# A change to a kernel

A Trainium2 kernel in raw Bass. Each change is traced through the code before it is run; then its result is given, and at the end why.

## The inputs

From the reference program:

~~~python
D_MODEL = 1024
BATCH = 1
SEQ = 512
DEPTH = 1
CHUNK = 64
N_MEM = 256
EPS = 1e-6
NEG_INF = -1e30
N_NORMS = 6
BRANCH_DIM = D_MODEL // 2
N_BRANCH = 3
HEAD_DIM = 64
A_Q_HEADS = BRANCH_DIM // HEAD_DIM
A_KV_HEADS = 2
A_GROUP = A_Q_HEADS // A_KV_HEADS
A_Q_DIM = A_Q_HEADS * HEAD_DIM
A_KV_DIM = A_KV_HEADS * HEAD_DIM
WINDOW = 128
WINDOW_CHUNKS = WINDOW // CHUNK
ATT_BLOCK = 128
SGU_CHUNK = 128
SGU_GROUPS = 4
SGU_DIM = BRANCH_DIM
SGU_GROUP_DIM = SGU_DIM // SGU_GROUPS
POOL_WINDOWS = (2, 4, 8, 16)
POOL_GROUPS = 4
POOL_DIM = BRANCH_DIM
POOL_GROUP_DIM = POOL_DIM // POOL_GROUPS
IN_SIZES = (A_Q_DIM, A_KV_DIM, A_KV_DIM, SGU_DIM, SGU_DIM, POOL_DIM, N_BRANCH * D_MODEL)
IN_DIM = A_Q_DIM + 2 * A_KV_DIM + 2 * SGU_DIM + POOL_DIM + N_BRANCH * D_MODEL
MEM_HEADS = 4
MEM_HEAD_DIM = 128
MEM_DIM = MEM_HEADS * MEM_HEAD_DIM
D_FF = 4 * D_MODEL
MLA_HEADS = 8
MLA_Q_RANK = 384
MLA_KV_RANK = 256
MLA_NOPE_DIM = 64
MLA_ROPE_DIM = 32
MLA_V_DIM = 64
FOX_HEADS = 8
def setup_inputs(seed=0):
    out = dict(first_inputs(seed))
    for name, value in second_inputs(seed + 1).items():
        if name != "x":
            out[name + "_2"] = value
    return out
def setup_inputs(seed=0):
    import zlib
    import numpy as np
    out = dict(_drawn_inputs(seed))
    spreads = {}
    factors = {'attn_sinks': 8.0,
     'b_ada_2': 8.0,
     'norm1_g_2': 8.0,
     'mla_qa_g_2': 8.0,
     'mla_kva_g_2': 8.0,
     'w_uq_2': 4.902,
     'mla_q_g_2': 8.0,
     'mla_k_g_2': 8.0,
     'fox_q_g_2': 8.0,
     'fox_k_g_2': 8.0,
     'b_f_2': 4.184,
     'norm2_g_2': 8.0}
    for name, (base, spread) in spreads.items():
        noise = np.random.default_rng([zlib.crc32(name.encode()), seed]).standard_normal(out[name].shape)
        drawn = base * np.exp(spread * noise) if base else spread * noise
        out[name] = __import__('jax').numpy.asarray(drawn.astype(out[name].dtype))
    for name, factor in factors.items():
        out[name] = (out[name] * factor).astype(out[name].dtype)
    return out
~~~

## The kernel

This version passes the check below. Parts that the changes do not touch are left out, as marked.

~~~python
import math
from contextlib import ExitStack
import numpy as np
import concourse.bass as bass
from concourse import mybir
F32 = mybir.dt.float32
U32 = mybir.dt.uint32
I32 = mybir.dt.int32
ALU = mybir.AluOpType
ACT = mybir.ActivationFunctionType
AX_X = mybir.AxisListType.X
ds = bass.ds
P = 128
SEQ = 512
NT = SEQ // P
D = 1024
KB = D // P
N_MEM = 256
EPS = 1e-6
FAR = 1e30
FF_BLOCKS = 32
CH = 1024
RING = 4
TOPK = 16
HEADS = 8
N_KEYS = 128
QK = 96
ROPE_HALF = 16
POOL_PAD = 16
UG = 4
ROWS_PER_TILE = HEADS * TOPK
PER_HEAD = TOPK // UG
AHEAD = 14
W_RING = 24
QUERY_GROUPS = 2 * (HEADS - 1)
COLS = {}
_at = 0
for _name, _n in (("c", 8), ("g0", 8), ("g1", 8), ("g2", 8), ("g3", 8), ("g4", 8), ("g5", 8),
                  ("g_mem", 8), ("pool_scale", 4), ("qa_g", 3), ("kva_g", 2), ("norm1_g", 8)):
    COLS[_name] = slice(_at, _at + _n)
    _at += _n
N_COLS = _at
ROWS = {}
_at = 0
for _name, _n in (("sinks", 8), ("b_f", 8), ("mla_q_g", QK), ("mla_k_g", QK), ("fox_q_g", 64), ("fox_k_g", 64)):
    ROWS[_name] = slice(_at, _at + _n)
    _at += _n
N_ROWS = _at
CST = {"ident": slice(0, 128), "mask_band": slice(128, 384), "mask_causal": slice(384, 896),
       "iota16": slice(896, 912), "inv_freq": slice(912, 928)}
N_CST = 928
STREAM = (("sgu_v", 4), ("pool_c", 4), ("sgu_u", 4), ("kv_mem_k", 4), ("kv_mem_v", 4), ("v_attn", 1), ("q_attn", 4), ("k_attn", 1), ("gate0", 8), ("branch0", 4), ("gate1", 8), ("branch1", 4), ("gate2", 8), ("branch2", 4),
          ("out", 8), ("q_mem", 4), ("o_mem", 4), ("up", 32), ("down", 32),
          ("cq_ckv", 5), ("misc", 1), ("fox_q", 4), ("fox_k", 4), ("fox_v", 4), ("ukv", 2), ("uq", 3), ("o2", 8), ("pq", 16))
N_CHUNKS = sum(n for _, n in STREAM)
LIN_MOD_COLS = 27 + 8 + 48 + 8 + 4 + 8 + 32 + 8 + 1
MAGIC = 12582912.0
TWO_PI_A = 6.28125
TWO_PI_B = 0.0019350051879882812
TWO_PI_C = 2 * math.pi - TWO_PI_A - TWO_PI_B
class Steps:
    def __init__(self, eng, own):
        self.eng, self.own, self.count, self.loop = eng, own, {}, None
    def value(self, sem):
        n = self.count.get(sem.name, 0)
        if self.loop is not None and sem.name in self.loop[1]:
            reg, per, base = self.loop
            return reg * per[sem.name] + n
        return n
    def tell(self, ins, sem, by=1):
        self.count[sem.name] = self.count.get(sem.name, 0) + by
        ins.then_inc(sem, by)
    def __call__(self, ins, sem=None):
        sem = self.own if sem is None else sem
        self.tell(ins, sem)
        self.eng.wait_ge(sem, self.value(sem))
    def enter(self, reg, per):
        self.loop = (reg, {s.name: k for s, k in per}, dict(self.count))
    def leave(self, iterations):
        _, per, base = self.loop
        for name, k in per.items():
            assert self.count[name] - base.get(name, 0) == k, (name, self.count[name], base.get(name, 0), k)
            self.count[name] = base.get(name, 0) + k * iterations
        self.loop = None
# ... lines 85 to 102 left out
def build(nc, T, out):
    plan = attention_plan()
    with ExitStack() as ctx:
        def sb(name, shape, dt=F32):
            return ctx.enter_context(nc.sbuf_tensor(name, shape, dt))
        def sem(name):
            return ctx.enter_context(nc.semaphore(name))
        main = sb("main", [P, 4 * 4096 + 20480])
        def region(lo, *shape):
            n = int(np.prod(shape))
            v = main[:, lo:lo + n]
            if len(shape) == 2:
                return v.rearrange("p (a b) -> p a b", a=shape[0])
            if len(shape) == 3:
                return v.rearrange("p (a b c) -> p a b c", a=shape[0], b=shape[1])
            return v
        X0, H0, Z0, S0, A0 = 0, 4096, 8192, 12288, 16384
# ... lines 120 to 152 left out
        q_tok = region(H0, NT, HEADS, QK)
        cqT = region(A0 + 4096, 5, SEQ)
        fqT = region(A0 + 8192, 4, SEQ)
        fkT = region(A0 + 10240, 4, SEQ)
        f_row = region(A0 + 12288, HEADS, SEQ)
        v_mla = region(A0 + 16384, NT, 512)
        v_fox = region(A0 + 18432, NT, 512)
        fq_tok = region(Z0, NT, 512)
        fk_tok = region(Z0 + 2048, NT, 512)
        sq_tok = region(S0, NT, HEADS * QK)
        rope_tmp = region(S0 + 3072, 1024)
        oT = region(H0, KB, SEQ)
        u_rows = region(A0, 2 * UG, D)
        v_rows = region(A0 + 8192, 2 * UG, D)
        x_tok = region(A0 + 16384, NT, D)
        h2_tok = region(S0, NT, D)
        h2T = region(Z0, KB, SEQ)
        qpT = region(X0, 2 * HEADS, SEQ)
        ring = sb("ring", [P, RING, CH])
        ada_ring = sb("ada_ring", [P, 2, CH])
        sub_keys = ada_ring[:, :, :].rearrange("p a b -> p (a b)").rearrange("p (k n) -> p k n", n=N_KEYS)
        mod = sb("mod", [P, 6, D])
        scores = [mod[:, 0:2, :].rearrange("p a b -> p (a b)"), ring[:, 0:2, :].rearrange("p a b -> p (a b)")]
        onehot = sb("onehot", [P, 2 * TOPK * TOPK])
        cols = sb("cols", [P, N_COLS])
        rows = sb("rows", [P, N_ROWS])
# ... lines 179 to 190 left out
        sink_e = sb("sink_e", [P, 2, HEADS])
        ident = cst[:, CST["ident"]]
        cand = cst[:, CST["mask_band"]]
        small = sb("small", [P, 580])
        def sm(lo, n):
            return small[:, lo:lo + n]
# ... lines 197 to 207 left out
        fq_col = sm(548, 32).rearrange("p (t h) -> p t h", t=NT)
        pos_i = sb("pos_i", [P, NT], I32)
        f_cum = diag[0:HEADS, :, :].rearrange("p a b -> p (a b)")
        f_log = mod[0:HEADS, 0, 0:512]
        psum = [ctx.enter_context(nc.psum_tensor(f"bank{i}", [P, 512], F32)) for i in range(8)]
        names = ("consts_in cols_in rows_in x_in mem_in sgu_in ada_b_in pos_in sub_in sel_in gn2_in "
                 "w_used lin_ready lin_evacuated sq_ready sumsq_ready std_ready diag_ready rbc_ready h_ready mem_ready "
                 "ones_ready acc_zero sig_c x_ready silu_ready v_sq_ready vstd_ready vs_ready wsp_ready yb_ready pooled_ready "
                 "pads_zero merged_ready hid_ready ada_used mod_ready cqn_ready "
                 "s_ready neg_ready p_ready pt_ready pt_copied av_done o_normed ot_ready ot_copied sink_arg sink_exp "
                 "fl_arg fl_exp fl_ready f_cum_ready trig_arg trig_ready gain_ready tok_sq tok_ss tok_std tok_ready "
                 "h2_sq h2_std h2_ready x2_ready sc_ready sc_copied top_arg top_exp "
                 "u_used gl_ready w_ready dg_ready v_used y_ready y_added stored "
                 "pe_own act_own dve_own pool_own").split()
        S = {n: sem(n) for n in names}
        w_landed = [sem(f"w_landed{i}") for i in range(RING)]
        ada_landed = [sem(f"ada_landed{i}") for i in range(2)]
        u_landed = [sem(f"u_landed{i}") for i in range(2 * UG)]
        v_landed = [sem(f"v_landed{i}") for i in range(2 * UG)]
        idx = sb("idx", [P, NT, ROWS_PER_TILE], U32)
        gate_w = sb("gate_w", [P, 2, ROWS_PER_TILE])
        top_v = sm(0, 2 * TOPK)
        top_i = sb("top_i", [P, 2 * TOPK], U32)
        top_if = sm(32, 2 * TOPK)
        best_v = sm(64, TOPK)
        best_i = sb("best_i", [P, TOPK], U32)
        best_hi = sb("best_hi", [P, 2 * TOPK], U32)
        best_f = sm(80, 2 * TOPK)
        e_f = sm(112, 2 * TOPK)
        gsum = sm(144, 2)
        dots = sm(146, 2 * UG).rearrange("p (a b) -> p a b", a=2)
        gl = sm(154, 2 * UG).rearrange("p (a b) -> p a b", a=2)
        wts = sm(162, W_RING * UG).rearrange("p (a b) -> p a b", a=W_RING)
        wdiag = diag
        block = ctx.enter_context(nc.Block())
        @block.sync
        def _(sp):
            w = T["w_stream"]
            sp.dma_start(cols[:, :], T["cols"]).then_inc(S["cols_in"], 16)
            for s in range(RING):
                sp.dma_start(ring[:, s, :], w[s]).then_inc(w_landed[s], 16)
            n = N_CHUNKS // RING
            with sp.Fori(1, n) as i:
                for s in range(RING):
                    sp.wait_ge(S["w_used"], i * RING + (s - RING + 1))
                    sp.dma_start(ring[:, s, :], w[ds(i * RING + s, 1)].rearrange("a p n -> p (a n)")).then_inc(w_landed[s], 16)
            for c in range(n * RING, N_CHUNKS):
                sp.wait_ge(S["w_used"], c - RING + 1)
                sp.dma_start(ring[:, c % RING, :], w[c]).then_inc(w_landed[c % RING], 16)
            for t in range(NT):
                sp.wait_ge(S["y_added"], t + 1)
                sp.dma_start(out[t * P:(t + 1) * P, :], x_tok[:, t, :]).then_inc(S["stored"], 16)
            sp.wait_ge(S["stored"], 16 * NT)
        @block.gpsimd
        def _(gp):
            gp.memset(ones[:, :], 1.0).then_inc(S["ones_ready"], 1)
            gp.memset(eps[:, :], EPS).then_inc(S["ones_ready"], 1)
            gp.memset(mod[:, :, :].rearrange("p a b -> p (a b)"), 0.0).then_inc(S["acc_zero"], 1)
            gp.dma_start(memT, T["memT"]).then_inc(S["mem_in"], 16)
            gp.dma_start(inv_cnt, T["inv_cnt"].to_broadcast([P, 4 * SEQ]).rearrange("p (a b) -> p a b", a=4)).then_inc(S["sgu_in"], 16)
            gp.dma_start(region(Z0 + 2048, 1024), T["sgu_rows"].to_broadcast([P, 1024])).then_inc(S["sgu_in"], 16)
            gp.dma_start(w_pool, T["w_pool"]).then_inc(S["sgu_in"], 16)
            gp.dma_start(w_spT, T["w_spT"]).then_inc(S["sgu_in"], 16)
            gp.dma_start(rows[:, :], T["rows"].to_broadcast([P, N_ROWS])).then_inc(S["rows_in"], 16)
            gp.dma_start(pos_i[:, :], T["positions"]).then_inc(S["pos_in"], 16)
            gp.wait_ge(S["acc_zero"], 1)
            gp.dma_start(mod[0:1, :, :].rearrange("p a b -> p (a b)"), T["b_ada"]).then_inc(S["ada_b_in"], 16)
            for p in range(48):
                if p >= 2:
                    gp.wait_ge(S["ada_used"], p - 1)
                k, s = p // 6, p % 6
                gp.dma_start(ada_ring[:, p % 2, :], T["w_ada"][k * P:(k + 1) * P, s * D:(s + 1) * D]).then_inc(ada_landed[p % 2], 16)
            gp.wait_ge(S["ada_used"], 48)
            gp.dma_start(sub_keys, T["sub_keys"]).then_inc(S["sub_in"], 16)
            gp.wait_ge(S["lin_evacuated"], LIN_MOD_COLS)
            gp.dma_start(sel, T["sel"]).then_inc(S["sel_in"], 16)
            gp.wait_ge(S["f_cum_ready"], 1)
            gp.dma_start(mod[:, 0, :], T["norm2_g"].to_broadcast([P, D])).then_inc(S["gn2_in"], 16)
            def gather(rows_buf, table, slot, t, j, landed):
                gp.indirect_dma_start(rows_buf[:, slot, :], None, table,
                                      bass.IndirectOffsetOnAxis(ap=idx[:, t, j:j + 1], axis=0)).then_inc(landed[slot], 16)
            n_groups = NT * ROWS_PER_TILE // UG
            per_tile = ROWS_PER_TILE // UG
            for g in range(n_groups + AHEAD + 1):
                if g < n_groups:
                    t, j0 = g // per_tile, g % per_tile * UG
                    if g % PER_HEAD == 0:
                        gp.wait_ge(S["top_arg"], g // PER_HEAD + 1)
                        if g == 0:
                            gp.wait_ge(S["x2_ready"], 2 * NT)
                    for s in range(UG):
                        if g >= 2:
                            gp.wait_ge(S["u_used"], UG * (g - 2) + s + 1)
                        gather(u_rows, T["peer_u"], g % 2 * UG + s, t, j0 + s, u_landed)
                q = g - (AHEAD + 1)
                if q >= 0:
                    t, j0 = q // per_tile, q % per_tile * UG
                    for s in range(UG):
                        if q >= 2:
                            gp.wait_ge(S["v_used"], UG * (q - 2) + s + 1)
                        gather(v_rows, T["peer_v"], q % 2 * UG + s, t, j0 + s, v_landed)
        @block.tensor
        def _(pe):
            st = Steps(pe, S["pe_own"])
            chunk = [0]
            release = [0]
            lin = [0]
            loop = [None]
            mm = pe.matmul
            def mmw(o, lhsT, rhs, **kw):
                ins = pe.matmul(o, lhsT, rhs, **kw)
                if release[0]:
                    ins.then_inc(S["w_used"], release[0])
                    release[0] = 0
                return ins
            def take():
                c = chunk[0]
                chunk[0] += 1
                v = 16 * (c // RING + 1)
                if loop[0] is not None:
                    v = loop[0][0] * (16 * (loop[0][1] // RING)) + v
                pe.wait_ge(w_landed[c % RING], v)
                return ring[:, c % RING, :]
            def bank():
                n = lin[0] - 3
                if loop[0] is not None:
                    pe.wait_ge(S["lin_evacuated"], loop[0][0] * loop[0][2] + n)
                elif n > 0:
                    pe.wait_ge(S["lin_evacuated"], n)
                lin[0] += 1
                return psum[(lin[0] - 1) % 4]
            def results(ins, n=1):
                ins.then_inc(S["lin_ready"], n)
            def loops(n, chunks, outs, body):
                assert chunks % RING == 0 and outs % 4 == 0 and lin[0] >= 4 and release[0] == 1
                c0, l0 = chunk[0], lin[0]
                with pe.Fori(0, n) as i:
                    loop[0] = (i, chunks, outs)
                    body()
                    loop[0] = None
                assert chunk[0] == c0 + chunks and lin[0] == l0 + outs and release[0] == 1
                chunk[0], lin[0] = c0 + n * chunks, l0 + n * outs
            def linear_fm(src, n_chunks, kb=KB, width=SEQ, first_wait=None):
                for c in range(n_chunks):
                    w = take()
                    for m in range(KB // kb):
                        b = bank()
                        for k in range(kb):
                            if first_wait is not None and c == 0 and m == 0:
                                first_wait(k)
                            last = mmw(b[:, 0:width], w[:, (m * kb + k) * P:(m * kb + k + 1) * P], src[:, k, 0:width],
                                      start=k == 0, stop=k == kb - 1)
                        results(last)
                    release[0] += 1
            def linear_tok(src, n_chunks, width, tiles=NT, kb=KB, first_wait=None):
                banks = [bank() for _ in range(tiles)]
                for c in range(n_chunks):
                    w = take()
                    for kk in range(kb // n_chunks):
                        k = c * (kb // n_chunks) + kk
                        if first_wait is not None:
                            first_wait(k)
                        for t in range(tiles):
# ... lines 371 to 375 left out
            sq_seen = [0]
            def norm(nb, tiles=NT, first=0):
                for k in range(nb):
                    sq_seen[0] += 1
                    pe.wait_ge(S["sq_ready"], sq_seen[0])
                    for t in range(tiles):
                        last = mm(psum[6][:, t:t + 1], sqT[:, first + k, t * P:(t + 1) * P], ones[:, 0:1],
                                  start=k == 0 and t == 0, stop=k == nb - 1, skip_group_check=True)
                last.then_inc(S["sumsq_ready"], 1)
                norms[0] += 1
                pe.wait_ge(S["diag_ready"], norms[0])
                mm(psum[7][:, 0:tiles * P], ones[:, :], diag[:, 0:tiles, :], start=True, stop=True).then_inc(S["rbc_ready"], 1)
            h_seen = [0]
            def h_block(k):
                pe.wait_ge(S["h_ready"], h_seen[0] + k + 1)
            def attend(kind, q_of, k_of, v_of):
# ... lines 392 to 395 left out
                for i in range(n + 6):
                    if i < n:
# ... lines 398 to 401 left out
                        b0, nk = x["blocks"][0], len(x["blocks"]) * P
                        mm(psum[3 + u % 3][:, 0:nk], q_of(x), k_of(x, b0 * P, nk), start=True, stop=True).then_inc(S["s_ready"], 1)
                    if 2 <= i <= n + 1:
                        x = units[i - 2]
# ... lines 406 to 487 left out
            def down():
                for m in range(4):
                    b = bank()
                    for q in range(4):
                        w = take()
                        for k in range(KB):
                            last = mmw(b[:, :], w[:, k * P:(k + 1) * P], hid[:, q * KB + k, :],
                                      start=q == 0 and k == 0, stop=q == 3 and k == KB - 1)
                        release[0] += 1
                    results(last)
# ... lines 498 to 518 left out
            pe.wait_ge(S["cqn_ready"], 5)
            def linear_latent(first, nb, width):
                ws = []
                for half in range(2):
                    banks = [bank() for _ in range(NT)]
                    for k in range(nb):
                        if half == 0:
                            ws.append(take())
                        for t in range(NT):
                            last = mmw(banks[t][:, 0:width], cqT[:, first + k, t * P:(t + 1) * P],
                                       ws[k][:, half * width:(half + 1) * width], start=k == 0, stop=k == nb - 1)
                    results(last, NT)
                release[0] += nb
# ... lines 532 to 545 left out
            def latent_heads(src):
                for h in range(HEADS):
                    b = bank()
                    for t in range(NT):
                        last = pe.transpose(b[0:QK, t * P:(t + 1) * P], src[:, t, h, :], ident)
                    results(last)
# ... lines 552 to 572 left out
            for t in range(NT):
                for half in range(2):
                    b = bank()
                    for j in range(4):
                        last = pe.transpose(b[:, j * P:(j + 1) * P], xT[:, half * 4 + j, t * P:(t + 1) * P], ident)
                    results(last)
            linear_tok(oT, 4, 512)
            linear_tok(oT, 4, 512)
            for t in range(NT):
                pe.wait_ge(S["h2_ready"], t + 1)
                for half in range(2):
                    b = bank()
                    for j in range(4):
                        last = pe.transpose(b[:, j * P:(j + 1) * P], h2_tok[:, t, (half * 4 + j) * P:(half * 4 + j + 1) * P], ident)
                    results(last)
            pe.wait_ge(S["lin_evacuated"], lin[0])
            pe.wait_ge(S["sub_in"], 16)
            def key_scores(n):
                t, h = n // HEADS, n % HEADS
                if n >= 2:
                    pe.wait_ge(S["sc_copied"], n - 1)
                for p in range(2):
                    last = mm(psum[4 + n % 2][:, p * P:(p + 1) * P], qpT[:, 2 * h + p, t * P:(t + 1) * P],
                              sub_keys[:, 2 * h + p, :], start=True, stop=True)
                last.then_inc(S["sc_ready"], 1)
            def group(t, reg, q, first=False, last_group=False):
                y = [psum[(6, 0)[t % 2] + half] for half in range(2)]
                for s in range(UG):
                    n = t * per_tile + q
                    v = 16 * (n // 2 + 1)
                    dg = n * UG + s + 1
                    if reg is not None:
                        v = reg * 16 + v
                        dg = reg * (2 * UG) + dg
                    pe.wait_ge(v_landed[q % 2 * UG + s], v)
                    pe.wait_ge(S["dg_ready"], dg)
                    for half in range(2):
                        ins = mm(y[half][:, :], wdiag[:, s, :], v_rows[:, q % 2 * UG + s, half * 512:(half + 1) * 512],
                                 start=first and s == 0, stop=last_group and s == UG - 1)
                    ins.then_inc(S["v_used"], 1)
            per_tile = ROWS_PER_TILE // UG
            for h in range(HEADS):
                linear_fm(h2T, 2)
                pe.wait_ge(S["lin_evacuated"], lin[0])
                key_scores(h)
            for t in range(NT):
                if t + 1 < NT:
                    for h in range(HEADS):
                        key_scores(HEADS * (t + 1) + h)
                if t >= 2:
                    pe.wait_ge(S["y_added"], t - 1)
                group(t, None, 0, first=True)
                group(t, None, 1)
                with pe.Fori(0, per_tile // 2 - 2) as i:
                    group(t, i, 2)
                    group(t, i, 3)
                group(t, None, per_tile - 2)
                group(t, None, per_tile - 1, last_group=True)
        @block.scalar
        def _(ac):
            st = Steps(ac, S["act_own"])
            lin = [0]
            loop = [None]
            def ready(n=1):
                lin[0] += n
                v = lin[0]
                if loop[0] is not None:
                    v = loop[0][0] * loop[0][1] + v
                ac.wait_ge(S["lin_ready"], v)
                return psum[(lin[0] - 1) % 4]
            def evac(dst, func=ACT.Copy, width=512, rows_=P, src=None, **kw):
                b = ready()
                s = b[0:rows_, 0:width] if src is None else src(b)
                ac.activation(dst, s, func, **kw).then_inc(S["lin_evacuated"], 1)
            def squares(src_of, nb, width=SEQ, wait=None):
                for k in range(nb):
                    if wait is not None:
                        wait(k)
                    ac.activation(sqT[:, k, 0:width], src_of(k), ACT.Square).then_inc(S["sq_ready"], 1)
            norms = [0]
            def norm_std(width, tiles=NT):
                norms[0] += 1
                ac.wait_ge(S["sumsq_ready"], norms[0])
                ac.activation(std[:, 0:tiles], psum[6][:, 0:tiles], ACT.Sqrt, scale=1.0 / width, bias=eps[:, 0:1])\
                  .then_inc(S["std_ready"], 1)
# ... lines 658 to 674 left out
            ac.wait_ge(S["v_sq_ready"], NT)
            ac.activation(std[:, :], rstd[:, :], ACT.Sqrt, scale=1.0 / 512, bias=eps[:, 0:1]).then_inc(S["vstd_ready"], 1)
            for j in range(4):
                evac(kmT[:, j, :], width=N_MEM)
# ... lines 679 to 685 left out
            def attend(kind, dst):
# ... lines 687 to 689 left out
                for i in range(n + 6):
# ... lines 691 to 703 left out
                    if 2 <= i <= n + 1:
# ... lines 705 to 708 left out
                        if u >= 2:
                            ac.wait_ge(S["av_done"], u - 1)
                        ac.activation(probsT[:, u % 2, 0:nk], psum[6 + u % 2][:, 0:nk], ACT.Copy).then_inc(S["pt_copied"], 1)
                        if x["last"]:
                            tile_end[i + 3] = (x["g"], x["t"])
                    if i in tile_end:
                        g, t = tile_end[i]
                        ac.wait_ge(S["ot_ready"], g + 1)
                        ac.activation(dst[:, 0:4, t * P:(t + 1) * P],
                                      psum[2][:, :].rearrange("p (a b) -> p a b", a=4), ACT.Copy).then_inc(S["ot_copied"], 1)
                assert len(tile_end) == NT
            attend("band", yaT)
# ... lines 721 to 738 left out
            def z_evac(k):
                b = ready()
                ac.activation(sqT[:, k, :], b[:, :], ACT.Square).then_inc(S["sq_ready"], 1)
                ac.activation(zT[:, k, :], b[:, :], ACT.Copy).then_inc(S["lin_evacuated"], 1)
            def residual_norms(k):
                squares(lambda b: xT[:, b, :], KB, wait=lambda b: ac.wait_ge(S["x_ready"], KB * k + b + 1))
# ... lines 745 to 773 left out
            for k in range(5):
                b = ready()
                ac.activation(sqT[:, k, :], b[:, :], ACT.Square).then_inc(S["sq_ready"], 1)
                ac.activation(cqT[:, k, :], b[:, :], ACT.Copy).then_inc(S["lin_evacuated"], 1)
            for t in range(NT):
                evac(misc_tok[:, t, :], width=40)
            def tok(dst):
                for t in range(NT):
                    evac(dst[:, t, :])
            def tok_squares(n, src, width):
                if n >= 1:
                    ac.wait_ge(S["tok_ss"], n)
                flat = src.rearrange("p t n -> p (t n)") if n < 2 else src.rearrange("p t h d -> p (t h d)")
                ac.activation(sq_tok.rearrange("p t n -> p (t n)")[:, 0:NT * HEADS * width], flat, ACT.Square)\
                  .then_inc(S["tok_std"], 1)
            def tok_std(n, width):
                ac.wait_ge(S["tok_ss"], n + 1)
                ac.activation(r_tok, ss_tok, ACT.Sqrt, scale=1.0 / width, bias=eps[:, 0:1]).then_inc(S["tok_std"], 1)
            tok(fq_tok)
            norm_std(384)
            norm_std(256)
            tok(fk_tok)
            ac.wait_ge(S["fl_arg"], 1)
            ac.activation(fl_b, fl_b, ACT.Exp, scale=-1.0).then_inc(S["fl_exp"], 1)
            ac.wait_ge(S["fl_exp"], 1)
            ac.activation(fl_b, fl_b, ACT.Ln, bias=ones[:, 0:1]).then_inc(S["fl_exp"], 1)
# ... lines 800 to 840 left out
            for t in range(NT):
                ac.wait_ge(S["x2_ready"], NT + t + 1)
                ac.activation(h2_tok[:, t, :], x_tok[:, t, :], ACT.Square, accum_out=std[:, t:t + 1]).then_inc(S["h2_sq"], 1)
                ac.wait_ge(S["h2_sq"], t + 1)
                ac.activation(rstd[:, t:t + 1], std[:, t:t + 1], ACT.Sqrt, scale=1.0 / D, bias=eps[:, 0:1]).then_inc(S["h2_std"], 1)
            for t in range(NT):
                for half in range(2):
                    b = ready()
                    ac.activation(h2T[:, half * 4:half * 4 + 4, t * P:(t + 1) * P],
                                  b[:, :].rearrange("p (a b) -> p a b", a=4), ACT.Copy).then_inc(S["lin_evacuated"], 1)
            def key_scores(n):
                if n % HEADS == 0 and n >= 2 * HEADS:
                    ac.wait_ge(S["top_arg"], n - HEADS)
                h = n % HEADS
                ac.wait_ge(S["sc_ready"], n + 1)
                ac.activation(scores[n // HEADS % 2][:, 2 * h * P:2 * (h + 1) * P], psum[4 + n % 2][:, 0:2 * P], ACT.Copy)\
                  .then_inc(S["sc_copied"], 1)
            def gate_exp(n):
                ac.wait_ge(S["top_arg"], n + 1)
                t, h = n // HEADS, n % HEADS
                g = gate_w[:, t % 2, h * TOPK:(h + 1) * TOPK]
                ac.activation(g, g, ACT.Exp, accum_out=gsum[:, n % 2:n % 2 + 1]).then_inc(S["top_exp"], 1)
            n_groups = NT * ROWS_PER_TILE // UG
            per_tile = ROWS_PER_TILE // UG
            def group(n):
                if n < n_groups:
                    ac.wait_ge(S["u_used"], UG * (n + 1))
                    if n >= 2:
                        ac.wait_ge(S["w_ready"], n - 1)
                    ac.activation(gl[:, n % 2, :], dots[:, n % 2, :], ACT.Gelu_apprx_tanh).then_inc(S["gl_ready"], 1)
                    if n % PER_HEAD == 2 and n // PER_HEAD + 2 < NT * HEADS:
                        gate_exp(n // PER_HEAD + 2)
                m = n - AHEAD
                if m >= 0:
                    ac.wait_ge(S["w_ready"], m + 1)
                    for s in range(UG):
                        if m >= 1:
                            ac.wait_ge(S["v_used"], UG * (m - 1) + s + 1)
                        ac.activation(wdiag[:, s, :], ident, ACT.Copy, scale=wts[:, m % W_RING, s:s + 1]).then_inc(S["dg_ready"], 1)
            for h in range(HEADS):
                for p in range(2):
                    evac(qpT[:, 2 * h + p, :])
                key_scores(h)
                if h < 2:
                    gate_exp(h)
                if h >= 1:
                    group(2 * h - 2)
                    group(2 * h - 1)
            for n in range(QUERY_GROUPS, n_groups + AHEAD):
                if n % per_tile == AHEAD and n // per_tile + 1 < NT:
                    for h in range(HEADS):
                        key_scores(HEADS * (n // per_tile + 1) + h)
                group(n)
        @block.vector
        def _(ve):
            st = Steps(ve, S["dve_own"])
            norms = [0]
            def spread(n_tiles=NT):
                norms[0] += 1
                ve.wait_ge(S["std_ready"], norms[0])
                st(ve.reciprocal(rstd[:, 0:n_tiles], std[:, 0:n_tiles]))
                st(ve.tensor_tensor(diag[:, 0:n_tiles, :], ident.unsqueeze(1).to_broadcast([P, n_tiles, P]),
                                    rstd[:, 0:n_tiles].unsqueeze(2).to_broadcast([P, n_tiles, P]), ALU.mult), S["diag_ready"])
                ve.wait_ge(S["rbc_ready"], norms[0])
            def scale_blocks(dst, src, gain, nb, sem_, width=SEQ):
                for k in range(nb):
                    st(ve.scalar_tensor_tensor(dst[:, k, :], src[:, k, :], gain[:, k:k + 1], psum[7][:, 0:width],
                                               ALU.mult, ALU.mult), sem_)
            def residual(gain, evacuated):
                spread()
                ve.wait_ge(S["lin_evacuated"], evacuated)
                for k in range(KB):
                    st(ve.scalar_tensor_tensor(zT[:, k, :], zT[:, k, :], gain[:, k:k + 1], psum[7][:, :], ALU.mult, ALU.mult))
                    st(ve.tensor_tensor(xT[:, k, :], xT[:, k, :], zT[:, k, :], ALU.add), S["x_ready"])
# ... lines 915 to 1076 left out
            def head_norm(n, src, gain, dd):
                flat = src.rearrange("p t n -> p (t n)") if n < 2 else src.rearrange("p t h d -> p (t h d)")
                v = flat.rearrange("p (a d) -> p a d", d=dd)
                ve.wait_ge(S["tok_std"], 2 * n + 1)
                st(ve.reduce_sum(ss_tok, sq_tok.rearrange("p t n -> p (t n)")[:, 0:32 * dd].rearrange("p (a d) -> p a d", d=dd), axis=AX_X),
                   S["tok_ss"])
                ve.wait_ge(S["tok_std"], 2 * n + 2)
                st(ve.reciprocal(r_tok, r_tok))
                st(ve.tensor_tensor(v, v, r_tok.unsqueeze(2).to_broadcast([P, 32, dd]), ALU.mult))
                st(ve.tensor_tensor(v, v, rows[:, ROWS[gain]].unsqueeze(1).to_broadcast([P, 32, dd]), ALU.mult),
                   S["tok_ready"] if n < 2 else None)
# ... lines 1088 to 1090 left out
                def times(dst, a, trig):
                    for t in range(NT):
                        tr = trig.rearrange("p (t d) -> p t d", t=NT)[:, t, :].unsqueeze(1).to_broadcast([P, HEADS, ROPE_HALF])
                        st(ve.tensor_tensor(dst[:, t, :, :], a[:, t, :, :], tr, ALU.mult))
# ... lines 1095 to 1117 left out
            for half in range(2):
                hs = slice(half * 512, (half + 1) * 512)
                for t in range(NT):
                    ve.wait_ge(S["lin_evacuated"], base + half * NT + t + 1)
                    st(ve.tensor_tensor(x_tok[:, t, hs], x_tok[:, t, hs], mod[:, 2, hs], ALU.mult))
                    st(ve.tensor_tensor(x_tok[:, t, hs], x_tok[:, t, hs], h2_tok[:, t, hs], ALU.add), S["x2_ready"])
# ... lines 1124 to 1128 left out
            def top16(vals, n, v_out, i_out):
                st(ve.max(v_out[:, 0:8], vals))
                st(ve.max_index(i_out[:, 0:8], v_out[:, 0:8], vals))
                st(ve.match_replace(vals, v_out[:, 0:8], vals, -3.0e38))
                st(ve.max(v_out[:, 8:16], vals))
                st(ve.max_index(i_out[:, 8:16], v_out[:, 8:16], vals))
            def route(n):
                t, h = n // HEADS, n % HEADS
                ve.wait_ge(S["sc_copied"], n + 1)
                for p in range(2):
                    k = 2 * h + p
                    top16(scores[t % 2][:, k * P:(k + 1) * P], P, top_v[:, p * TOPK:(p + 1) * TOPK], top_i[:, p * TOPK:(p + 1) * TOPK])
                st(ve.tensor_copy(top_if[:, :], top_i[:, :]))
                c3 = cand.rearrange("p (i j) -> p i j", i=TOPK)
                st(ve.tensor_tensor(c3, top_v[:, 0:TOPK].unsqueeze(2).to_broadcast([P, TOPK, TOPK]),
                                    top_v[:, TOPK:].unsqueeze(1).to_broadcast([P, TOPK, TOPK]), ALU.add))
                top16(cand, 256, best_v[:, :], best_i[:, :])
                st(ve.tensor_scalar(best_hi[:, 0:TOPK], best_i[:, :], 4, None, ALU.logical_shift_right))
                st(ve.tensor_scalar(best_hi[:, TOPK:], best_i[:, :], 15, None, ALU.bitwise_and))
                st(ve.tensor_copy(best_f[:, :], best_hi[:, :]))
                oh = onehot[:, :].rearrange("p (k i) -> p k i", i=TOPK)
                st(ve.tensor_tensor(oh, best_f[:, :].unsqueeze(2).to_broadcast([P, 2 * TOPK, TOPK]),
                                    cst[:, CST["iota16"]].unsqueeze(1).to_broadcast([P, 2 * TOPK, TOPK]), ALU.is_equal))
                for p in range(2):
                    o = oh[:, p * TOPK:(p + 1) * TOPK, :]
                    st(ve.tensor_tensor(o, o, top_if[:, p * TOPK:(p + 1) * TOPK].unsqueeze(1).to_broadcast([P, TOPK, TOPK]), ALU.mult))
                st(ve.reduce_sum(e_f[:, :], oh, axis=AX_X))
                st(ve.scalar_tensor_tensor(e_f[:, 0:TOPK], e_f[:, 0:TOPK], float(N_KEYS), e_f[:, TOPK:], ALU.mult, ALU.add))
                st(ve.tensor_copy(idx[:, t, h * TOPK:(h + 1) * TOPK], e_f[:, 0:TOPK]))
                st(ve.tensor_scalar(gate_w[:, t % 2, h * TOPK:(h + 1) * TOPK], best_v[:, :], best_v[:, 0:1], None, ALU.subtract), S["top_arg"])
                ve.wait_ge(S["top_exp"], n + 1)
                st(ve.reciprocal(gsum[:, n % 2:n % 2 + 1], gsum[:, n % 2:n % 2 + 1]))
                g = gate_w[:, t % 2, h * TOPK:(h + 1) * TOPK]
                st(ve.tensor_scalar(g, g, gsum[:, n % 2:n % 2 + 1], None, ALU.mult))
            route(0)
            route(1)
            per_tile = ROWS_PER_TILE // UG
            def weigh(n):
                t, q = n // per_tile, n % per_tile
                ve.wait_ge(S["gl_ready"], n + 1)
                if n >= W_RING:
                    ve.wait_ge(S["dg_ready"], UG * (n - W_RING + 1))
                st(ve.tensor_tensor(wts[:, n % W_RING, :], gl[:, n % 2, :], gate_w[:, t % 2, q * UG:(q + 1) * UG], ALU.mult), S["w_ready"])
            def finish(t):
                ve.wait_ge(S["v_used"], ROWS_PER_TILE * (t + 1))
                for half in range(2):
                    hs = slice(half * 512, (half + 1) * 512)
                    st(ve.tensor_tensor(h2_tok[:, t, hs], psum[(6, 0)[t % 2] + half][:, :], mod[:, 5, hs], ALU.mult))
                    st(ve.tensor_tensor(x_tok[:, t, hs], x_tok[:, t, hs], h2_tok[:, t, hs], ALU.add),
                       S["y_added"] if half else None)
            for t in range(NT):
                for q in range(per_tile):
                    n = t * per_tile + q
                    for s in range(UG):
                        slot = n % 2 * UG + s
                        ve.wait_ge(u_landed[slot], 16 * (n // 2 + 1))
                        if n >= 2 and s == 0:
                            ve.wait_ge(S["gl_ready"], n - 1)
                        st(ve.tensor_tensor_reduce(out=u_rows[:, slot, :], in0=u_rows[:, slot, :], in1=h2_tok[:, t, :], scale=1.0,
                                                   scalar=0.0, op0=ALU.mult, op1=ALU.add, accum_out=dots[:, n % 2, s:s + 1]), S["u_used"])
                    if n >= 1:
                        weigh(n - 1)
                    if n % PER_HEAD == 2 and n // PER_HEAD + 2 < NT * HEADS:
                        route(n // PER_HEAD + 2)
                    if t >= 1 and q == AHEAD + 6:
                        finish(t - 1)
            weigh(NT * per_tile - 1)
            finish(NT - 1)
def _chunks_fm(w, kb=KB):
    K, N = w.shape
    blocks = w.reshape(K // P, P, N // P, P).transpose(2, 1, 0, 3)
    blocks = blocks.reshape(N // P, P, K)
    if K <= CH:
        m = CH // K
        return blocks.reshape(N // P // m, m, P, K).transpose(0, 2, 1, 3).reshape(-1, P, CH)
    return blocks.reshape(N // P, P, K // CH, CH).transpose(0, 2, 1, 3).reshape(-1, P, CH)
def _chunks_tok(w, pad=0):
    K, N = w.shape
    per = CH // N
    if pad:
        a = w.reshape(K // P, P, N).transpose(1, 0, 2).reshape(1, P, K // P * N)
        return np.concatenate([a, np.zeros((1, P, CH - a.shape[2]), w.dtype)], axis=2)
    if N * (K // P) < CH or CH % N:
        a = w.reshape(K // P, P, N)
        return np.concatenate([a, np.zeros((K // P, P, CH - N), w.dtype)], axis=2) if N < CH else a
    return w.reshape(K // P // per, per, P, N).transpose(0, 2, 1, 3).reshape(-1, P, CH)
def lay_out(i):
    g = lambda n: np.asarray(i[n])
    x, w_in, w_in2 = g("x")[0], g("w_in")[0], g("w_in_2")
    col = lambda v: v.reshape(-1, P).T
# ... lines 1219 to 1240 left out
    gn = g("g_norm")[0]
    cols = np.concatenate([col(g("c_2")[0])] + [col(gn[k]) for k in range(6)] +
                          [col(g("g_mem")[0]), col(g("pool_scale")[0]), col(g("mla_qa_g_2")), col(g("mla_kva_g_2")),
                           col(g("norm1_g_2"))], axis=1)
    rows = np.concatenate([g("attn_sinks")[0], g("b_f_2"), g("mla_q_g_2"), g("mla_k_g_2"), g("fox_q_g_2"), g("fox_k_g_2")])[None]
    r, c = np.arange(P)[:, None], np.arange(256)[None]
    qc, kc = r // 64 + 2, c // 64
    band = np.where((kc <= qc) & (kc >= qc - 2), 0.0, FAR)
    causal = np.where(np.arange(SEQ)[None] <= r + SEQ - P, 0.0, FAR)
    inv_freq = (np.float32(10000.0) ** (-np.arange(0, 32, 2, dtype=np.float32) / np.float32(32))).astype(np.float32)
    cst = np.concatenate([np.eye(P), band, causal, np.tile(np.arange(16), (P, 1)), np.tile(inv_freq, (P, 1))], axis=1).astype(np.float32)
    t = np.arange(SEQ)
    inv_cnt = np.concatenate([1.0 / np.minimum(t + 1, w) for w in (2, 4, 8, 16)]).astype(np.float32)[None]
    sel = np.repeat(np.eye(HEADS), P, axis=1).astype(np.float32)
    c_ = np.ascontiguousarray
    return {
        "w_stream": c_(np.concatenate(parts, axis=0)), "xT": c_(fm(x)), "memT": c_(fm(g("mem")[0])), "cols": c_(cols),
        "rows": c_(rows), "cst": c_(cst), "inv_cnt": c_(inv_cnt), "sel": c_(sel),
        "sgu_rows": c_(np.concatenate([g("g_sgu")[0], g("b_spatial")[0].reshape(-1)])[None]),
        "w_pool": c_(g("w_pool")[0].transpose(1, 0, 2)), "w_spT": c_(g("w_spatial")[0].transpose(2, 0, 1)),
        "positions": c_(g("positions_2")[0].reshape(NT, P).T), "b_ada": c_(g("b_ada_2")[None]), "w_ada": c_(g("w_ada_2")),
        "norm2_g": c_(g("norm2_g_2")[None]),
        "sub_keys": c_(g("sub_keys_2").reshape(2 * HEADS, N_KEYS, P).transpose(2, 0, 1)),
        "peer_u": c_(g("peer_u_2")), "peer_v": c_(g("peer_v_2")),
    }
def kernel(**inputs):
    import concourse.bacc as bacc
    from concourse.bass_utils import run_bass_kernel_spmd
    nc = bacc.Bacc("TRN2", target_bir_lowering=False, num_devices=1)
    arrays = lay_out(inputs)
    T = {n: nc.dram_tensor("in_" + n, a.shape, mybir.dt.from_np(a.dtype), kind="ExternalInput").ap() for n, a in arrays.items()}
    out = nc.dram_tensor("out", (SEQ, D), F32, kind="ExternalOutput").ap()
    build(nc, T, out)
    r = run_bass_kernel_spmd(nc, [{"in_" + n: a for n, a in arrays.items()}], core_ids=[0])
    return np.asarray(r.results[0]["out"]).reshape(1, SEQ, D)
~~~

## The check

Each version is built for the chip and then run in the instruction-level simulator with its race detector on. The run must end, and the outputs must be finite and agree with the reference within bounds. A version can fail by a data race, a semaphore race, a deadlock, NaN or inf, wrong values, a read of memory that it has not written, or a refusal by the build. The simulator fills memory that was never written with NaN and refuses most reads of bytes that still belong to an earlier tile.

## Change 1, to the kernel above

~~~diff
--- before.py
+++ after.py
@@ -27,12 +27,13 @@
 QK = 96
 ROPE_HALF = 16
 POOL_PAD = 16
-UG = 4
+UG = 2
+SLOTS = 8
+G_BUFS = SLOTS // UG
 ROWS_PER_TILE = HEADS * TOPK
 PER_HEAD = TOPK // UG
-AHEAD = 14
-W_RING = 24
-QUERY_GROUPS = 2 * (HEADS - 1)
+AHEAD = 1
+W_RING = 8
 COLS = {}
 _at = 0
 for _name, _n in (("c", 8), ("g0", 8), ("g1", 8), ("g2", 8), ("g3", 8), ("g4", 8), ("g5", 8),
@@ -162,8 +163,7 @@
         sq_tok = region(S0, NT, HEADS * QK)
         rope_tmp = region(S0 + 3072, 1024)
         oT = region(H0, KB, SEQ)
-        u_rows = region(A0, 2 * UG, D)
-        v_rows = region(A0 + 8192, 2 * UG, D)
+        pair_rows = region(A0, SLOTS, 2, D)
         x_tok = region(A0 + 16384, NT, D)
         h2_tok = region(S0, NT, D)
         h2T = region(Z0, KB, SEQ)
@@ -217,13 +217,12 @@
                  "s_ready neg_ready p_ready pt_ready pt_copied av_done o_normed ot_ready ot_copied sink_arg sink_exp "
                  "fl_arg fl_exp fl_ready f_cum_ready trig_arg trig_ready gain_ready tok_sq tok_ss tok_std tok_ready "
                  "h2_sq h2_std h2_ready x2_ready sc_ready sc_copied top_arg top_exp "
-                 "u_used gl_ready w_ready dg_ready v_used y_ready y_added stored "
+                 "u_used gl_ready w_ready dg_ready v_used y_added stored "
                  "pe_own act_own dve_own pool_own").split()
         S = {n: sem(n) for n in names}
         w_landed = [sem(f"w_landed{i}") for i in range(RING)]
         ada_landed = [sem(f"ada_landed{i}") for i in range(2)]
-        u_landed = [sem(f"u_landed{i}") for i in range(2 * UG)]
-        v_landed = [sem(f"v_landed{i}") for i in range(2 * UG)]
+        pair_landed = [sem(f"pair_landed{i}") for i in range(SLOTS)]
         idx = sb("idx", [P, NT, ROWS_PER_TILE], U32)
         gate_w = sb("gate_w", [P, 2, ROWS_PER_TILE])
         top_v = sm(0, 2 * TOPK)
@@ -283,29 +282,16 @@
             gp.dma_start(sel, T["sel"]).then_inc(S["sel_in"], 16)
             gp.wait_ge(S["f_cum_ready"], 1)
             gp.dma_start(mod[:, 0, :], T["norm2_g"].to_broadcast([P, D])).then_inc(S["gn2_in"], 16)
-            def gather(rows_buf, table, slot, t, j, landed):
-                gp.indirect_dma_start(rows_buf[:, slot, :], None, table,
-                                      bass.IndirectOffsetOnAxis(ap=idx[:, t, j:j + 1], axis=0)).then_inc(landed[slot], 16)
-            n_groups = NT * ROWS_PER_TILE // UG
-            per_tile = ROWS_PER_TILE // UG
-            for g in range(n_groups + AHEAD + 1):
-                if g < n_groups:
-                    t, j0 = g // per_tile, g % per_tile * UG
-                    if g % PER_HEAD == 0:
-                        gp.wait_ge(S["top_arg"], g // PER_HEAD + 1)
-                        if g == 0:
-                            gp.wait_ge(S["x2_ready"], 2 * NT)
-                    for s in range(UG):
-                        if g >= 2:
-                            gp.wait_ge(S["u_used"], UG * (g - 2) + s + 1)
-                        gather(u_rows, T["peer_u"], g % 2 * UG + s, t, j0 + s, u_landed)
-                q = g - (AHEAD + 1)
-                if q >= 0:
-                    t, j0 = q // per_tile, q % per_tile * UG
-                    for s in range(UG):
-                        if q >= 2:
-                            gp.wait_ge(S["v_used"], UG * (q - 2) + s + 1)
-                        gather(v_rows, T["peer_v"], q % 2 * UG + s, t, j0 + s, v_landed)
+            for n in range(NT * ROWS_PER_TILE):
+                t, j = n // ROWS_PER_TILE, n % ROWS_PER_TILE
+                if j % TOPK == 0:
+                    gp.wait_ge(S["top_arg"], n // TOPK + 1)
+                if n == 0:
+                    gp.wait_ge(S["x2_ready"], 2 * NT)
+                if n >= SLOTS:
+                    gp.wait_ge(S["v_used"], n - SLOTS + 1)
+                gp.indirect_dma_start(pair_rows[:, n % SLOTS, :, :].rearrange("p a b -> p (a b)"), None, T["peer_uv"],
+                                      bass.IndirectOffsetOnAxis(ap=idx[:, t, j:j + 1], axis=0)).then_inc(pair_landed[n % SLOTS], 16)
         @block.tensor
         def _(pe):
             st = Steps(pe, S["pe_own"])
@@ -595,39 +581,28 @@
                     last = mm(psum[4 + n % 2][:, p * P:(p + 1) * P], qpT[:, 2 * h + p, t * P:(t + 1) * P],
                               sub_keys[:, 2 * h + p, :], start=True, stop=True)
                 last.then_inc(S["sc_ready"], 1)
-            def group(t, reg, q, first=False, last_group=False):
+            per_tile = ROWS_PER_TILE // UG
+            def group(t, q):
                 y = [psum[(6, 0)[t % 2] + half] for half in range(2)]
                 for s in range(UG):
-                    n = t * per_tile + q
-                    v = 16 * (n // 2 + 1)
-                    dg = n * UG + s + 1
-                    if reg is not None:
-                        v = reg * 16 + v
-                        dg = reg * (2 * UG) + dg
-                    pe.wait_ge(v_landed[q % 2 * UG + s], v)
-                    pe.wait_ge(S["dg_ready"], dg)
+                    n = (t * per_tile + q) * UG + s
+                    pe.wait_ge(S["dg_ready"], n + 1)
                     for half in range(2):
-                        ins = mm(y[half][:, :], wdiag[:, s, :], v_rows[:, q % 2 * UG + s, half * 512:(half + 1) * 512],
-                                 start=first and s == 0, stop=last_group and s == UG - 1)
+                        ins = mm(y[half][:, :], wdiag[:, n % (2 * UG), :], pair_rows[:, n % SLOTS, 1, half * 512:(half + 1) * 512],
+                                 start=q == 0 and s == 0, stop=q == per_tile - 1 and s == UG - 1)
                     ins.then_inc(S["v_used"], 1)
-            per_tile = ROWS_PER_TILE // UG
             for h in range(HEADS):
                 linear_fm(h2T, 2)
                 pe.wait_ge(S["lin_evacuated"], lin[0])
                 key_scores(h)
             for t in range(NT):
-                if t + 1 < NT:
-                    for h in range(HEADS):
-                        key_scores(HEADS * (t + 1) + h)
                 if t >= 2:
                     pe.wait_ge(S["y_added"], t - 1)
-                group(t, None, 0, first=True)
-                group(t, None, 1)
-                with pe.Fori(0, per_tile // 2 - 2) as i:
-                    group(t, i, 2)
-                    group(t, i, 3)
-                group(t, None, per_tile - 2)
-                group(t, None, per_tile - 1, last_group=True)
+                for q in range(per_tile):
+                    if q == per_tile // 2 - AHEAD and t + 1 < NT:
+                        for h in range(HEADS):
+                            key_scores(HEADS * (t + 1) + h)
+                    group(t, q)
         @block.scalar
         def _(ac):
             st = Steps(ac, S["act_own"])
@@ -868,26 +843,23 @@
                     if n >= 2:
                         ac.wait_ge(S["w_ready"], n - 1)
                     ac.activation(gl[:, n % 2, :], dots[:, n % 2, :], ACT.Gelu_apprx_tanh).then_inc(S["gl_ready"], 1)
-                    if n % PER_HEAD == 2 and n // PER_HEAD + 2 < NT * HEADS:
+                    if n % PER_HEAD == PER_HEAD // 2 and n // PER_HEAD + 2 < NT * HEADS:
                         gate_exp(n // PER_HEAD + 2)
                 m = n - AHEAD
                 if m >= 0:
                     ac.wait_ge(S["w_ready"], m + 1)
                     for s in range(UG):
-                        if m >= 1:
-                            ac.wait_ge(S["v_used"], UG * (m - 1) + s + 1)
-                        ac.activation(wdiag[:, s, :], ident, ACT.Copy, scale=wts[:, m % W_RING, s:s + 1]).then_inc(S["dg_ready"], 1)
+                        if m >= 2:
+                            ac.wait_ge(S["v_used"], UG * (m - 2) + s + 1)
+                        ac.activation(wdiag[:, m % 2 * UG + s, :], ident, ACT.Copy, scale=wts[:, m % W_RING, s:s + 1]).then_inc(S["dg_ready"], 1)
             for h in range(HEADS):
                 for p in range(2):
                     evac(qpT[:, 2 * h + p, :])
                 key_scores(h)
                 if h < 2:
                     gate_exp(h)
-                if h >= 1:
-                    group(2 * h - 2)
-                    group(2 * h - 1)
-            for n in range(QUERY_GROUPS, n_groups + AHEAD):
-                if n % per_tile == AHEAD and n // per_tile + 1 < NT:
+            for n in range(n_groups + AHEAD):
+                if n % per_tile == per_tile // 2 and n // per_tile + 1 < NT:
                     for h in range(HEADS):
                         key_scores(HEADS * (n // per_tile + 1) + h)
                 group(n)
@@ -1180,17 +1152,18 @@
                 for q in range(per_tile):
                     n = t * per_tile + q
                     for s in range(UG):
-                        slot = n % 2 * UG + s
-                        ve.wait_ge(u_landed[slot], 16 * (n // 2 + 1))
+                        slot = n * UG + s
+                        ve.wait_ge(pair_landed[slot % SLOTS], 16 * (slot // SLOTS + 1))
                         if n >= 2 and s == 0:
                             ve.wait_ge(S["gl_ready"], n - 1)
-                        st(ve.tensor_tensor_reduce(out=u_rows[:, slot, :], in0=u_rows[:, slot, :], in1=h2_tok[:, t, :], scale=1.0,
+                        u_row = pair_rows[:, slot % SLOTS, 0, :]
+                        st(ve.tensor_tensor_reduce(out=u_row, in0=u_row, in1=h2_tok[:, t, :], scale=1.0,
                                                    scalar=0.0, op0=ALU.mult, op1=ALU.add, accum_out=dots[:, n % 2, s:s + 1]), S["u_used"])
                     if n >= 1:
                         weigh(n - 1)
-                    if n % PER_HEAD == 2 and n // PER_HEAD + 2 < NT * HEADS:
+                    if n % PER_HEAD == PER_HEAD // 2 and n // PER_HEAD + 2 < NT * HEADS:
                         route(n // PER_HEAD + 2)
-                    if t >= 1 and q == AHEAD + 6:
+                    if t >= 1 and q == 2:
                         finish(t - 1)
             weigh(NT * per_tile - 1)
             finish(NT - 1)
@@ -1261,7 +1234,7 @@
         "positions": c_(g("positions_2")[0].reshape(NT, P).T), "b_ada": c_(g("b_ada_2")[None]), "w_ada": c_(g("w_ada_2")),
         "norm2_g": c_(g("norm2_g_2")[None]),
         "sub_keys": c_(g("sub_keys_2").reshape(2 * HEADS, N_KEYS, P).transpose(2, 0, 1)),
-        "peer_u": c_(g("peer_u_2")), "peer_v": c_(g("peer_v_2")),
+        "peer_uv": c_(np.concatenate([g("peer_u_2"), g("peer_v_2")], axis=1)),
     }
 def kernel(**inputs):
     import concourse.bacc as bacc
~~~

### Trace

1. Hunks in order.
   - Constants: `UG` 4→2, new `SLOTS = 8` and `G_BUFS`, `AHEAD` 14→1, `W_RING` 24→8. `QUERY_GROUPS` goes. `PER_HEAD` becomes 8, `per_tile` 64, `n_groups` 256.
   - Regions: `pair_rows = region(A0, SLOTS, 2, D)` replaces `u_rows` and `v_rows`.
   - Semaphores: `y_ready` goes, and `pair_landed[8]` replaces `u_landed`/`v_landed`.
   - Pool queue: one gather per row from `peer_uv`, gated by `v_used`.
   - TensorE: unrolled groups, `wdiag` slot `n % 4`, no landed wait, key scores moved to q == 31.
   - ScalarE: `wdiag` is double-buffered, `gate_exp` sits at n % 8 == 4, key scores at n % 64 == 32, and no groups run inside the head loop.
   - VectorE: waits on `pair_landed`, `route` at n % 8 == 4, `finish` at q == 2.
   - `lay_out`: `peer_uv` is the two tables concatenated.

2. Space. `pair_rows` takes 8·2·1024 = 16384 floats, A0 to A0+16384. The old buffers took 8192 + 8192 over the same span, and `x_tok` starts at A0+16384. `dots` and `gl` shrink to 4 columns each (146..149, 154..157) and `wts` to 16 (162..177), each inside its former range. No overlap arises.

3. Are the bytes free at the first gather? The upper half once held `fqT`, `fkT` and `f_row`, and is now written from n = 4 on instead of 15 groups later. Gather 0 waits `top_arg` >= 1 and `x2_ready` >= 8. `x2_ready` follows the evacuated `linear_tok(oT, ...)` results, so TensorE has passed the attention. `top_arg` needs `sc_copied`, which needs the queries made from `h2T`. Some reading code of `f_row` is left out, but its products feed that chain. Closed by those two waits.

4. Gather operands. `pair_rows[:, n % SLOTS, :, :]` flattens to 2048 contiguous floats. A `peer_uv` row is 1024 of u then 1024 of v, 2048 floats. Half 0 is read by VectorE (`pair_rows[:, slot % SLOTS, 0, :]`), half 1 by TensorE. The old gathers used the tables with axis-0 row indices and rows of D, so axis 1 is the right concatenation axis. Partitions come from dim 0.

5. Are indices ready? n = 0 waits `top_arg` 1, n = 16 waits 2, n = 128 waits 9, n = 496 waits 32. Each is head n // 16 + 1, and `route` writes `idx` before the increment. `route(2)` runs at group 4 and its rows start at group 16; `route(31)` runs at group 236 and its rows start at 248. This holds.

6. Slot reuse. Gather 8 waits `v_used` >= 1, gather 511 waits 504, so the matmul on row n-8 is complete. Is VectorE's in-place `tensor_tensor_reduce` on that row also complete? The matmul waited `dg_ready` n+1, that copy waited `w_ready` m+1, and `weigh(m)` comes after both reductions of group m, each with its own wait through `st`. The chain is transitive through completion increments, so the removed `u_used` wait is covered.

7. The removed `v_landed` wait on TensorE: can half 1 be read before it lands? Both halves come in one DMA. VectorE waits `16 * (slot // SLOTS + 1)`: slot 0 needs 16, slot 8 needs 32, slot 511 needs 1024. The Trainium skill's page on DMA bandwidth and descriptors says only the full 16 means all data landed, and warns about two transfers in flight on one semaphore. Here the next transfer on a slot is issued only after `v_used` for the previous one, so increments cannot mix. TensorE inherits the order through `w_ready` and `dg_ready`.

8. `wdiag`. ScalarE writes `m % 2 * UG + s`; TensorE reads row 2m+s modulo 4. m = 3, s = 1: slot 3; n = 7: 7 % 4 = 3. Before rewriting, m = 2, s = 0 waits `v_used` >= 1 and m = 255, s = 1 waits 508, row 507, which used slot 3. Groups 0 and 1 write slots 0..3 unguarded by `v_used`; earlier users of `diag` lie before the query linears whose results ScalarE waited for. `diag` must have four blocks, which `diag[:, 0:tiles, :]` with NT tiles confirms.

9. Small rings. `gelu(n)` overwrites `gl[n % 2]` after `w_ready` >= n-1, so `weigh(n-2)` is done. The reduction of group n overwrites `dots[n % 2]` after `gl_ready` >= n-1, so `gelu(n-2)` is done. `weigh(8)` waits `dg_ready` >= 2, the two copies of group 0. All three match.

10. Deadlock in steady state? VectorE group n needs gathers 2n and 2n+1, hence `v_used` >= 2n-6, groups up to n-4. Those need ScalarE's group n-3, which needs `u_used` 2n-4 and `w_ready` n-3, both earlier than VectorE's position. Four groups of slots against a lead of one leaves room.

11. Start-up. ScalarE's head loop depends on VectorE only through `gate_exp(0)` and `gate_exp(1)`, and `route(0)`/`route(1)` need `sc_copied` 1 and 2 and, after their `top_arg` increments, `top_exp` 1 and 2. VectorE then waits at `weigh(0)` until ScalarE leaves the loop, while TensorE finishes the eight heads. No cycle.

12. Routes and `gate_exp`. At VectorE n = 4, `weigh(3)` is done, then `route(2)` waits `top_exp` 3. ScalarE `group(4)` needs `u_used` 10 and `w_ready` 3, runs the gelu, then waits `top_arg` 3. Its previous `group(3)` needs only `w_ready` 3. This proceeds.

13. Key scores for the next tile. TensorE finishes q = 30, then issues `key_scores(8)`, whose wait is `sc_copied` >= 7, already met; 10 needs 9. ScalarE's `group(31)` writes diagonal 30, then at n = 32 it copies the scores before `group(32)` writes diagonal 31. The placement agrees exactly: `per_tile // 2 - AHEAD` = 31. Tile 2 copies wait `top_arg` >= 8, met by `route(7)` at group 44; tile 3 waits 16, met at 108. `route(8)` at group 52 comes after the copies.

14. PSUM. The score banks are 4 and 5, y uses 6/7 or 0/1, so a start in banks 4/5 does not clear the open y group. `start=q == 0 and s == 0` fires once per half in its own bank. Tile 2 waits `y_added` 1 before rewriting 6/7; tile 3 waits 2 for 0/1.

15. `finish(0)` at VectorE n = 66 waits `v_used` >= 128. The last diagonal, 63, is written by ScalarE `group(64)`, which needs `u_used` 130 and `w_ready` 64, both already given. It overwrites `h2_tok[:, 0]` after all tile-0 reductions. At the end, `group(256)` skips the gelu and waits `w_ready` 256 from the trailing `weigh(255)`, then `finish(3)` waits 512.

16. Names. `y_ready` and `QUERY_GROUPS` have no remaining printed use, and left-out lines cannot be judged. `per_tile` is defined before TensorE's `group` and its loops.

17. Weighing. No place ended in a fault. The riskiest new access is TensorE's read of `pair_rows[:, n % SLOTS, 1, ...]` without a landed wait, closed by `pe.wait_ge(S["dg_ready"], n + 1)` behind VectorE's `pair_landed` wait. The forecast is a pass, with residual risk in the unseen lines and in the builder's handling of the 8 KiB gathered row.

Verdict before the run: it passes the check (chance of passing: 89 in 100).

### Result

The version passed the check. It also gave the right result on a Trainium2 chip.

## Why change 1 passed

A near version deadlocked:

~~~text
DeadlockException: Deadlock detected!
simulate(): machine quiescent with 42 timeline(s) still parked — deadlock:
  core 0 I-105: parked on SemWait { wait: SyncWait { sync_type: semaphore, id: 173, ant_name: Some("y_added"), wait_mode: sem_ge_imm, wait_value: Some(1), wait_reg: None }, receive_overhead_ns: 0 }
  core 0 I-12571: parked on SemWait { wait: SyncWait { sync_type: semaphore, id: 185, ant_name: Some("pair_landed0"), wait_mode: sem_ge_imm, wait_value: Some(32), wait_reg: None }, receive_overhead_ns: 11 }
[cut]
~~~

From that version to this one:

~~~diff
--- before.py
+++ after.py
@@ -597,10 +597,10 @@
                 key_scores(h)
             for t in range(NT):
-                if t + 1 < NT:
-                    for h in range(HEADS):
-                        key_scores(HEADS * (t + 1) + h)
                 if t >= 2:
                     pe.wait_ge(S["y_added"], t - 1)
                 for q in range(per_tile):
+                    if q == per_tile // 2 - AHEAD and t + 1 < NT:
+                        for h in range(HEADS):
+                            key_scores(HEADS * (t + 1) + h)
                     group(t, q)
         @block.scalar
~~~

The tightest place is where TensorE issues the next tile's key scores. `key_scores(10)` waits for `sc_copied` 9, and ScalarE makes that copy only at `n % per_tile == per_tile // 2`, n = 32. By then it has written diagonals 0 to 30. `if q == per_tile // 2 - AHEAD` puts the scores after TensorE's groups 0 to 30, so both queues follow the same order.

The near version issued them before group 0. TensorE would stop at `key_scores(10)` with `v_used` at 0. Gather 8 waits for `v_used` >= 1, so VectorE's row 8 waits on `pair_landed0` for 16 * (8 // 8 + 1) = 32, the value in the message. ScalarE's `group(3)` also waits for `v_used` 1, so n = 32 is never reached. The `y_added` wait for 1 is likely the output store. The TensorE wait is not among the printed lines; it follows from the code.

The earlier kernel also issued scores before the groups. There ScalarE copied them at `n % per_tile == AHEAD`, before the tile's first diagonal, and the u gathers waited for their slots only on `u_used`, so VectorE could reach that point without TensorE's products.

The rule comes from the code: in-order queues must meet their mutual waits in a compatible order. The shared row's early TensorE read is covered by `pair_landed`, `w_ready` and `dg_ready`.

The trace in hindsight. The forecast was right. Step 13 decided it by placing both score blocks at diagonal 31; steps 6 and 7 closed slot reuse and the unwaited half. Step 12 is false in "`group(3)` needs only `w_ready` 3": it also needs `u_used` 8 and, for m = 2, `v_used` 1 and 2. That `v_used` wait is part of the near version's stall; here TensorE supplies it. Step 17 named the half-row read as the riskiest place, while the near run shows the score placement was at least as fragile. The pass settles the doubt about the 8 KiB gathered row for the simulator, and the separate chip run gave the right result. Steps 3 and 16 left unseen lines open; nothing failed there.

To carry over. When two gathers with separate release conditions become one slot freed only by the last consumer, recheck every block that this consumer issues before its first release, and match its position to the other queue's step by step.
